# A change to a kernel

A Trainium2 kernel in raw Bass. Each change is traced through the code before it is run; then its result is given, and at the end why.

## The inputs

From the reference program:

~~~python
D_MODEL = 1024
BATCH = 1
SEQ = 256
DEPTH = 1
GRID_W = 64
HEAD_DIM = 64
N_HEADS_DIL = 8
N_HEADS_NA = 8
WIDTH_DIL = N_HEADS_DIL * HEAD_DIM
WIDTH_NA = N_HEADS_NA * HEAD_DIM
DIL_PATTERNS = ((128, 1), (512, 4), (2048, 16))
QUERY_BLOCK = 64
NA_ROWS_MAX = 8
NA_COLS = 16
T5_BUCKETS = 32
T5_MAX_DISTANCE = 1024
D_FF = 2816
CONV_WIDTH = 3
RMS_EPS = 1e-6
IN_SPLITS = (WIDTH_DIL, WIDTH_DIL, WIDTH_DIL, WIDTH_NA, WIDTH_NA, WIDTH_NA, D_MODEL, D_MODEL)
IN_COLS = sum(IN_SPLITS)
DEPTH_2 = 2
MOBA_HEADS = 8
MOBA_BLOCK = 256
MOBA_TOPK = 3
SB_HEADS = 8
MLA_HEADS = 8
MLA_Q_LORA = 256
MLA_KV_LORA = 128
MLA_NOPE = 64
MLA_ROPE = 32
MLA_V = 64
MLA_QK = MLA_NOPE + MLA_ROPE
ROPE_THETA = 500000.0
PARTIAL_ROT = HEAD_DIM // 4
Q_BLOCK = 128
N_BRANCH = 3
BRANCH_W = 512
N_SUB = 3
EPS = 1e-6
MOBA_W = MOBA_HEADS * HEAD_DIM
SB_W = SB_HEADS * HEAD_DIM
SPLIT_1 = 3 * MOBA_W
SPLIT_2 = SPLIT_1 + 3 * SB_W
SPLIT_3 = SPLIT_2 + MLA_Q_LORA
SPLIT_4 = SPLIT_3 + MLA_KV_LORA
def setup_inputs(seed=0):
    out = dict(first_inputs(seed))
    for name, value in second_inputs(seed + 1).items():
        if name != "x":
            out[name + "_2"] = value
    return out
def setup_inputs(seed=0):
    import zlib
    import numpy as np
    out = dict(_drawn_inputs(seed))
    spreads = {}
    factors = {'g_mix': 5.625, 'g_ffn': 3.05, 'conv_b': 5.983, 'mla_q_norm_2': 5.852}
    for name, (base, spread) in spreads.items():
        noise = np.random.default_rng([zlib.crc32(name.encode()), seed]).standard_normal(out[name].shape)
        drawn = base * np.exp(spread * noise) if base else spread * noise
        out[name] = __import__('jax').numpy.asarray(drawn.astype(out[name].dtype))
    for name, factor in factors.items():
        out[name] = (out[name] * factor).astype(out[name].dtype)
    return out
~~~

## The kernel

This version passes the check below. Parts that the changes do not touch are left out, as marked.

~~~python
from contextlib import ExitStack
import numpy as np
import concourse.bass as bass
from concourse import mybir
F32 = mybir.dt.float32
F32R = mybir.dt.float32r
ACT = mybir.ActivationFunctionType
ALU = mybir.AluOpType
P = 128
SEQ = 256
D = 1024
KT = D // P
HEADS = 8
HD = 64
D_FF = 2816
FT = D_FF // P
# ... lines 17 to 19 left out
LAYERS = 2
# ... lines 21 to 25 left out
CH = 16 * P
RAW = 3
SPLIT = 3
# ... lines 29 to 36 stand in the diff
              + [f"branch.{n}.{h}" for n in range(2) for h in range(2)])
MIX_HEAD = ["moba." + n for n in QKV[:4]]
MIX_SLOTS = (["moba." + n for n in QKV[4:]] + ["sb." + n for n in QKV] + ["lat.0", "lat.1"]
# ... lines 40 to 52 left out
NAMES = chunk_names()
AT = {n: c for c, n in enumerate(NAMES)}
CHUNKS = len(NAMES)
def units_of(name):
    kind = name.split(".")[1]
    if kind in ("out", "down", "down0", "down2"):
# ... lines 59 to 66 stand in the diff
    kind = NAMES[unit[0]].split(".")[1]
    return kind in ("up", "up0", "up2", "branch") or (kind == "ukv" and unit[1] >= 2)
ADA_ONCE = 48
ADA_LAYER = 72
ADA_ALL = ADA_ONCE + LAYERS * ADA_LAYER
# ... lines 72 to 74 left out
    at = [-1] * ADA_START
# ... lines 76 to 94 left out
    at, out = 0, {}
# ... lines 96 to 103 left out
CCOL, NCCOL = columns(("ident", P), ("ones", P), ("causal", TRI))
# ... lines 105 to 111 left out
    def up(self, *labels, n=1):
        self.count += n
        for label in labels:
            self.seen[label] = self.count
        return self.sem, n
    def at(self, label):
        return self.sem, (1 if self.known is None else self.known[label])
def program(nc, d, known):
    with ExitStack() as ctx:
        def sb(name, shape, dt=F32, scope=ctx):
            return scope.enter_context(nc.sbuf_tensor(name, shape, dt))
        raw = sb("raw", [P, RAW, CH])
        sb("weight_shift", [P, 56])
        hi = [sb(f"hi{i}", [P, CH], F32R) for i in range(SPLIT)]
# ... lines 126 to 136 stand in the diff
        work_all = sb("work", [P, 4, 2 * SEQ])
        work = [work_all[:, i, :] for i in range(4)]
        par = sb("par", [P, NPCOL])
        lpar = sb("lpar", [P, LAYERS, NLCOL])
        con = sb("con", [P, NCCOL])
# ... lines 142 to 148 stand in the diff
        total_of_half = sb("total_of_half", [P, 2])
        factor = sb("factor", [P, 2])
        mn = sb("mn", [P, 2, 2])
# ... lines 152 to 164 stand in the diff
            br_lo = sb("br_lo", [P, 12, SEQ], F32R, scope)
            gates_a = sb("gates_a", [P, 12, SEQ], F32, scope)
            with ExitStack() as inner:
                gates_b = sb("gates_b", [P, 8, SEQ], F32, inner)
            lat = sb("lat", [P, 4, SEQ], F32, scope)
            lat_sq = sb("lat_sq", [P, 3, SEQ], F32, scope)
# ... lines 171 to 177 stand in the diff
            obr_lo = sb("obr_lo", [P, 8, SEQ], F32R, scope)
            ogates = sb("ogates", [P, 16, SEQ], F32, scope)
            bcon = sb("bcon", [P, NBCOL], F32, scope)
            bias = [sb(f"bias{i}", [P, 2 * SEQ], F32, scope) for i in range(3)]
        with ExitStack() as scope:
            ada_s = sb("ada_s", [P, ADA_START - NADA, D], F32, scope)
        lin = ctx.enter_context(nc.psum_tensor("lin", [P, 2, 512], F32))
        att = ctx.enter_context(nc.psum_tensor("att", [P, 4, 512], F32))
# ... lines 186 to 189 left out
        def signal(name):
            signals[name] = Signal(ctx.enter_context(nc.semaphore(name)), name, known)
            return signals[name]
# ... lines 193 to 202 left out
        s_mm, s_scored, s_turned, s_pv = signal("mm"), signal("scored"), signal("turned"), signal("pv")
        s_summed, s_rotated, s_across = signal("summed"), signal("rotated"), signal("across")
        s_hi, s_taken_a, s_silu = signal("hi"), signal("taken_a"), signal("silu")
        s_squared, s_r, s_h_hi, s_part_a = signal("squared"), signal("r"), signal("h_hi"), signal("part_a")
        s_whole, s_act_hi = signal("whole"), signal("act_hi")
        s_exped, s_pt_copied, s_logged, s_w = signal("exped"), signal("pt_copied"), signal("logged"), signal("w")
        s_o_hi, s_gated, s_conved, s_lat_hi = signal("o_hi"), signal("gated"), signal("conved"), signal("lat_hi")
        s_tanh, s_merged_hi = signal("tanh"), signal("merged_hi")
        s_lo, s_taken_v, s_ada_used, s_mods = signal("lo"), signal("taken_v"), signal("ada_used"), signal("mods")
        s_maxed, s_normed, s_o_taken, s_sp, s_d = (signal("maxed"), signal("normed"), signal("o_taken"),
                                                   signal("sp"), signal("d"))
# ... lines 214 to 219 stand in the diff
        ident = con[:, CCOL["ident"]]
        ones = con[:, CCOL["ones"]]
        def two(ap):
# ... lines 223 to 237 left out
            return at[:, 0:4, :], at[:, 4:8, :], at[:, 8:12, :].rearrange("p a t -> p (a t)").rearrange(
                "p (u n) -> p u n", u=2)
        m_qn, m_qr, m_kn, m_kr = ra[:, 0:4, :], ra[:, 4:6, :], ra[:, 6:10, :], ra[:, 10, :]
# ... lines 241 to 246 stand in the diff
            if tag == "out":
                return flat2(oa[:, 8:12, :])
# ... lines 249 to 263 left out
        def score_bank(heads, s):
            if heads[s][0] == "sb":
                return (att[:, 0, :], att[:, 1, :], pt[:])[(s - FIRST_SB) % 3]
            return att[:, s % 2, :]
        turned_at = [pt[:], nps[:], att[:, 0, :], att[:, 1, :]]
        def turned_tile(t):
# ... lines 270 to 275 stand in the diff
            return h if h < ADA_START else (h - ADA_START) % NADA
        def ada_buffer(h):
# ... lines 278 to 281 left out
        def _(eng):
            def load_chunk(c):
                if c >= RAW:
                    eng.wait_ge(*s_lo.at(c - RAW))
# ... lines 286 to 324 left out
        def _(eng):
            nc.gpsimd.memset(eps[:], EPS).then_inc(*s_eps_made.up("eps"))
# ... lines 327 to 356 left out
        def _(eng):
            mm = nc.tensor.matmul
# ... lines 359 to 362 left out
            def free_bank(unit):
                if unit == WIDE:
                    return bank_of(unit)
                if unit in BEFORE:
                    before = BEFORE[unit]
                    eng.wait_ge(*(s_taken_v if taken_by_vector(before) else s_taken_a).at(before))
                return lin[:, BANK[unit], :]
            def fm(name):
                c = AT[name]
                eng.wait_ge(*s_lo.at(c))
                out = free_bank((c, 0))
                s = c % SPLIT
                for j in range(2):
                    for t in range(KT):
                        b = slice((j * KT + t) * P, (j * KT + t + 1) * P)
                        ins = three(out[:, j * SEQ:(j + 1) * SEQ], hi[s][:, b], lo[s][:, b], h_hi[:, t, :],
                                    h_lo[:, t, :], t == 0, t == KT - 1)
# ... lines 380 to 385 stand in the diff
                    out = free_bank((c, 0))
                    outs.append(out)
                    for t in (0, 2, 1, 3, 4, 5, 6, 7):
                        if i == 0:
                            eng.wait_ge(*(s_h_hi_v if t in (2, 3) else s_h_hi).at((tag, t)))
# ... lines 391 to 399 stand in the diff
                        if i == 0:
# ... lines 401 to 407 stand in the diff
                outs = {}
                def first_part(name, tiles):
                    c = AT[name]
                    for t in tiles:
                        if name == one:
                            eng.wait_ge(*(s_h_hi_v if t in (2, 3, 6, 7) else s_h_hi).at((tag, t)))
                        for j in range(2):
                            b = slice((j * KT + t) * P, (j * KT + t + 1) * P)
                            o = outs[name][:, j * SEQ:(j + 1) * SEQ]
                            mm(o, hi[c % SPLIT][:, b], h_hi[:, t, :], start=t == 0 and j == 0, stop=False,
                               skip_group_check=True)
# ... lines 419 to 429 left out
                eng.wait_ge(*s_lo.at(AT[one]))
                outs[one] = free_bank((AT[one], 0))
                first_part(one, (0, 2, 1, 3))
                keep_busy(6, att[:, 2, :])
                first_part(one, (4, 6, 5, 7))
                second_part(one, range(4))
                eng.wait_ge(*s_lo.at(AT[two]))
                outs[two] = free_bank((AT[two], 0))
# ... lines 438 to 443 stand in the diff
                out = free_bank((c, 0))
                s = c % SPLIT
                for j in range(2):
                    for t in range(KT):
                        b = slice(t * SEQ, (t + 1) * SEQ)
                        ins = three(out[:, j * SEQ:(j + 1) * SEQ], h_hi[:, t, j * P:(j + 1) * P],
                                    h_lo[:, t, j * P:(j + 1) * P], hi[s][:, b], lo[s][:, b], t == 0, t == KT - 1)
                ins.then_inc(*s_mm.up((c, 0), c))
            def branch(name):
                l, _, n, half = name.split(".")
# ... lines 454 to 457 left out
                eng.wait_ge(*s_lo.at(c))
                s = c % SPLIT
                for part in range(2):
# ... lines 461 to 466 left out
                    ins.then_inc(*s_mm.up((c, part), *([c] if part else [])))
            def latent_q(name):
                c = AT[name]
                eng.wait_ge(*s_lat_lo.at(name[0]))
                eng.wait_ge(*s_lo.at(c))
                s = c % SPLIT
                for part in range(3):
# ... lines 474 to 479 left out
                    ins.then_inc(*s_mm.up((c, part), *([c] if part == 2 else [])))
            def latent_kv(name):
                c = AT[name]
                eng.wait_ge(*s_lo.at(c))
                s = c % SPLIT
                for part in range(4):
# ... lines 486 to 495 left out
                    ins.then_inc(*s_mm.up((c, part), *([c] if part == 3 else [])))
# ... lines 497 to 508 left out
            def by_rows(stage, count, a_hi, a_lo, ready):
# ... lines 510 to 519 left out
                for k in range(count - 2):
                    c = AT[f"{stage}.{k}"]
                    eng.wait_ge(*s_lo.at(c))
# ... lines 523 to 526 left out
                    ins.then_inc(*s_mm.up(c))
                for a in range(2):
                    for k in (count - 2, count - 1):
                        c = AT[f"{stage}.{k}"]
                        for kk in range(2):
                            if a == 0:
                                eng.wait_ge(*s_lo.at(c))
                                ready(2 * k + kk)
                            ins = one(k, kk, a)
                        if a == 1 and k == count - 2:
                            ins.then_inc(*s_mm.up(c))
                    ins.then_inc(*s_mm.up((stage, a), *([c] if a else [])))
            def out_proj(l):
                def ready(t):
                    if t % 2 == 0:
                        eng.wait_ge(*s_h.at((l + ".merged", t // 2)))
# ... lines 543 to 548 stand in the diff
                for _ in range(n):
                    mm(bank[:, 0:SEQ], ones, con[:, 0:SEQ], start=True, stop=True)
            def turn_tokens(tag, buf, a):
                for t in range(KT):
# ... lines 553 to 566 left out
            def scores(l, heads, *steps):
                products = []
                for s in steps:
# ... lines 570 to 593 left out
                    elif kind == "sb":
                        q, k, _ = qkv_of(l, kind)
# ... lines 596 to 598 left out
                    else:
                        q, k, _ = qkv_of(l, kind)
# ... lines 601 to 610 left out
            def turned(l, heads, s):
                kind, h = heads[s]
                w = work[s % 2]
                if kind == "sb":
                    eng.wait_ge(*s_sp.at((l, s)))
                    bank = score_bank(heads, s)
                    mm(bank[:, 0:SEQ], dcon[:, DCOL["neg_tri"]], w[:, 0:SEQ], start=False, stop=False,
                       skip_group_check=True)
                    mm(bank[:, P:SEQ], dcon[:, DCOL["neg_ones"]], w[:, SEQ:TRI], start=False, stop=True,
                       skip_group_check=True)
                    ins = mm(bank[:, SEQ:TRI], dcon[:, DCOL["neg_tri"]], w[:, SEQ:TRI], start=False, stop=True,
                             skip_group_check=True)
                else:
                    eng.wait_ge(*s_normed.at((l, s)))
                    before = [i for i in range(s % 2, s, 2) if heads[i][0] != "sb"]
                    if before:
                        eng.wait_ge(*s_pt_copied.at((l, before[-1])))
# ... lines 628 to 636 left out
            def values(l, heads, s):
# ... lines 638 to 640 left out
                if h % 4 == 0:
                    if kind == "mla":
                        eng.wait_ge(*s_taken_v.at((AT[f"{l}.ukv"], 3)))
# ... lines 644 to 649 left out
                for u in range(2):
                    for i in range(2):
# ... lines 652 to 656 left out
                        else:
                            ins = mm(out[:, q0:SEQ], v[:, 1, cols], w[:, SEQ:2 * SEQ - q0], start=False, stop=True,
                                     skip_group_check=True)
# ... lines 660 to 668 left out
            def latent_sums(l):
# ... lines 670 to 673 left out
                mm(nps[:, SEQ:2 * SEQ], ones, sq[:, 2, :], start=True, stop=True).then_inc(*s_summed.up(l + ".lat"))
# ... lines 675 to 707 left out
            for k in range(2, FT):
                fm(f"o.up.{k}")
            down("o.down")
            eng.wait_ge(*s_dcon_in.at("dcon"))
            for l in map(str, range(LAYERS)):
# ... lines 713 to 719 stand in the diff
                rotary_moba(l, "q0")
                tm(f"{l}.moba.v0")
                rotary_moba(l, "k0")
                fm(f"{l}.moba.q1")
                mixing(l, MIX_HEADS, MIX_SLOTS, {
                    0: lambda: rotary_moba(l, "q1"), 2: lambda: rotary_moba(l, "k1"), 11: lambda: latent_sums(l),
                    12: lambda: rotary_mla(l, "k"), 14: lambda: rotary_mla(l, "q")})
                out_proj(l)
# ... lines 728 to 734 stand in the diff
            act = nc.scalar.activation
            def split(c):
                if c >= CHUNKS:
                    return
                eng.wait_ge(*s_arrived[c % RAW].at(c))
                if c >= SPLIT:
                    eng.wait_ge(*s_mm.at(c - SPLIT))
                act(hi[c % SPLIT][:], raw[:, c % RAW, :], ACT.Copy).then_inc(*s_hi.up(c))
            def log_exp():
                nc.scalar.preload_act_table_set("natural_log_exp_and_others")
            def root(tag, a, total_at, rest):
                nc.scalar.drain()
                act(factor[:, a:a + 1], total[:, a, total_at:total_at + 1], ACT.Ln, bias=rest, scale=1.0 / D)
                nc.scalar.drain()
                act(factor[:, a:a + 1], factor[:, a:a + 1], ACT.Exp, scale=-0.5).then_inc(*s_r.up((tag, a)))
            def split_half(c, part):
                if c >= CHUNKS:
                    return
                if part == 0:
                    eng.wait_ge(*s_arrived[c % RAW].at(c))
                    eng.wait_ge(*s_mm.at(c - SPLIT))
                cols = slice(part * HALF, (part + 1) * HALF)
                act(hi[c % SPLIT][:, cols], raw[:, c % RAW, cols], ACT.Copy).then_inc(
                    *s_hi.up(c if part else (c, 0)))
            def half_done(a):
                nc.scalar.drain()
                act(total_of_half[:, a:a + 1], total[:, a, 0:1], ACT.Identity, bias=eps[:, 0:1], scale=1.0 / D)
            def factor_of_result(tag, banks, a):
                eng.wait_ge(*s_mm.at((banks, a)))
                act(work[2 * a], att[:, 2 * a, :], ACT.Square, accum_out=total[:, a, 0:1]).then_inc(
# ... lines 765 to 782 left out
            def scaled_quarters(tag, buf):
                nc.scalar.drain()
# ... lines 785 to 788 left out
            def norms(post, banks, pre, buf, c):
# ... lines 790 to 794 left out
                if normed:
                    factor_of_result(post, banks, 1)
# ... lines 797 to 799 left out
            def h_first(tag, shift, mods, g):
                eng.wait_ge(*s_mods.at(mods))
                def from_x(out, t):
# ... lines 803 to 817 stand in the diff
                    from_x(turned_tile(t), t).then_inc(*s_whole.up((tag, t)))
            def h_start(tag, shift, mods, t0):
                eng.wait_ge(*s_mods.at((mods, t0)))
                for t in (t0, t0 + 1):
                    eng.wait_ge(*s_across.at((tag, t // 2)))
                    act(h_hi[:, t, :], across(t), ACT.Identity, bias=mod[:, shift + t:shift + t + 1],
                        scale=gain[:, t:t + 1]).then_inc(*s_h_hi.up((tag, t)))
            def whole_start(tag, shift, t0):
                for t in range(t0, t0 + 4):
                    if t == t0 + 2:
                        eng.wait_ge(*s_h_hi_v.at((tag, t0 + 3)))
                    eng.wait_ge(*s_across.at((tag, t // 2)))
                    act(turned_tile(t), across(t), ACT.Identity, bias=mod[:, shift + t:shift + t + 1],
                        scale=gain[:, t:t + 1]).then_inc(*s_whole.up((tag, t)))
            def take(name):
# ... lines 833 to 836 left out
                eng.wait_ge(*s_mm.at((c, 0)))
# ... lines 838 to 863 left out
            def take_latent_q(l, part):
                c = AT[l + ".uq"]
                eng.wait_ge(*s_mm.at((c, part)))
                out = m_qr if part == 0 else m_qn[:, 2 * part - 2:2 * part, :]
                act(out, two(lin[:, BANK[(c, part)], :]), ACT.Copy, scale=-MLA_QK ** -0.5).then_inc(
                    *s_taken_a.up((c, part)))
            def take_latent_k(l, part):
                c = AT[l + ".ukv"]
                eng.wait_ge(*s_mm.at((c, part)))
                act(m_kn[:, 2 * part:2 * part + 2, :], two(lin[:, BANK[(c, part)], :]), ACT.Copy).then_inc(
                    *s_taken_a.up((c, part)))
            def exps(l, heads, s):
                kind, h = heads[s]
                w = work[s % 2]
                if kind == "sb":
# ... lines 879 to 882 left out
                    nc.scalar.drain()
                    act(w, w, ACT.Exp, scale=-1.0)
                    nc.scalar.drain()
# ... lines 886 to 893 left out
            def turned(l, heads, s):
# ... lines 895 to 899 left out
                else:
                    n = TRI if kind in ("moba", "mla") else 2 * SEQ
                    eng.wait_ge(*s_turned.at((l, s)))
                    act(w[:, 0:n], turn_bank(s)[:, 0:n], ACT.Copy).then_inc(*s_pt_copied.up((l, s)))
            def o_first(l, s):
                n = s // 2
                eng.wait_ge(*s_pv.at((l, s)))
                act(branch_tiles(l)[0][:, n, :], att[:, 2 + n % 2, 0:SEQ], ACT.Copy).then_inc(*s_o_hi.up((l, n)))
            def merged_first(l, g):
                buf = oa if l == "o" else rb
                eng.wait_ge(*s_merged.at((l, g)))
                act(m_hi[:, g:g + 2, :], buf[:, g:g + 2, :], ACT.Copy, scale=0.5).then_inc(*s_merged_hi.up((l, g)))
# ... lines 912 to 937 left out
                    for f in late.get(s, []):
                        f()
# ... lines 940 to 946 stand in the diff
            eng.wait_ge(*s_cond_in.at(0))
            act(cs[:], cs[:], ACT.Silu).then_inc(*s_silu.up(0))
            eng.wait_ge(*s_x_in.at("x"))
            eng.wait_ge(*s_eps_made.at("eps"))
            log_exp()
            for a in range(2):
                act(att[:, 2:4, :], two(x[:, a, :]), ACT.Square, accum_out=total[:, a, 0:1])
                root("norm1", a, 0, eps[:, 0:1])
                nc.scalar.drain()
# ... lines 956 to 974 left out
            def act_first(k):
                eng.wait_ge(*s_glu.at(k))
                act(act_hi[:, k, :], work[2 + k % 2][:, SEQ:2 * SEQ], ACT.Copy).then_inc(*s_act_hi.up(k))
            for k in range(FT):
                c = AT[f"o.up.{k}"]
                eng.wait_ge(*s_mm.at((c, 0)))
# ... lines 981 to 989 left out
                act(work[2 + k % 2][:, 0:SEQ], work[k % 2][:, SEQ:2 * SEQ], ACT.Gelu_apprx_tanh).then_inc(
                    *s_gated.up(("o.up", k)))
            eng.wait_ge(*s_cond_b_in.at(1))
            act(cs[:], cs[:], ACT.Silu).then_inc(*s_silu.up(1))
# ... lines 994 to 1000 left out
            factor_of_x("0.pre0", "norm3", 0)
            factor_of_x("norm3", "down", 1)
            factor_of_x("0.pre0", "norm3", 1)
            scaled_quarters("0.pre0", flat_f)
            for l in map(str, range(LAYERS)):
# ... lines 1006 to 1011 stand in the diff
                down(l + ".down0")
                norms(l + ".post0", l + ".down0", l + ".pre1", flat_f, AT[f"{l}.moba.k0"])
# ... lines 1014 to 1018 left out
                def square_q():
                    nc.scalar.drain()
                    act(lat_sq[:, 0:2, :], lat[:, 0:2, :], ACT.Square).then_inc(
                        *s_squared.up((l + ".lat", 0)))
                def square_kv():
                    nc.scalar.drain()
                    act(lat_sq[:, 2, :], lat[:, 2, :], ACT.Square).then_inc(
                        *s_squared.up((l + ".lat", 1)))
                def latent_r():
# ... lines 1028 to 1030 left out
                    nc.scalar.drain()
                    act(rs[:], rs[:], ACT.Exp, scale=-0.5).then_inc(*s_r.up(l + ".lat"))
                def latent_first():
                    eng.wait_ge(*s_lat.at(l))
                    act(lat_hi, lat[:, 0:3, :], ACT.Copy).then_inc(*s_lat_hi.up(l))
                def tanh_of(k):
                    out = gate_tiles(l, 2 * k, 2)
                    nc.scalar.drain()
# ... lines 1039 to 1049 left out
                for k in range(2):
                    split(AT[f"{l}.out.{k}"] + SPLIT)
                norms(tag, l + ".out", l + ".pre2", rb[:, 0:8, :], AT[f"{l}.up2.1"])
# ... lines 1053 to 1058 stand in the diff
                down(l + ".down2")
                if l == "0":
                    norms("0.post2", "0.down2", "1.pre0", flat_f, AT["1.up0.1"])
# ... lines 1062 to 1065 left out
        def _(eng):
            ve = nc.vector
            tt, ts, stt = ve.tensor_tensor, ve.tensor_scalar, ve.scalar_tensor_tensor
            ada_done = []
            def split(c):
# ... lines 1071 to 1073 left out
                tt(lo[c % SPLIT][:], raw[:, c % RAW, :], hi[c % SPLIT][:].bitcast(F32), ALU.subtract).then_inc(
                    *s_lo.up(c))
            def split_half(c, part):
# ... lines 1077 to 1080 left out
                tt(lo[c % SPLIT][:, cols], raw[:, c % RAW, cols], hi[c % SPLIT][:, cols].bitcast(F32),
                   ALU.subtract).then_inc(*s_lo.up(c if part else (c, 0)))
# ... lines 1083 to 1093 left out
            def shift_and_gain(tag, a, b, g, out):
                assert a + 16 <= len(ada_done)
                ve.drain()
                tt(mod[:, a:a + 16], ada_out[:, a:a + 16], b, ALU.add)
                ve.drain()
                stt(out, mod[:, a + 8:a + 16], 1.0, g, ALU.add, ALU.mult).then_inc(*s_mods.up(tag))
                ve.drain()
            def start_gain(t0):
                assert len(ada_done) >= 8 + 2 * t0
                both = slice(0, 16)
                ve.drain()
                tt(two(mod[:, both])[:, :, t0:t0 + 4], two(ada_out[:, both])[:, :, t0:t0 + 4],
                   two(par[:, PCOL["b_ada"]][:, both])[:, :, t0:t0 + 4], ALU.add)
                ve.drain()
                stt(gain[:, t0:t0 + 4], mod[:, 8 + t0:12 + t0], 1.0, par[:, PCOL["g_mix"]][:, t0:t0 + 4], ALU.add,
                    ALU.mult).then_inc(*s_mods.up(("o.0", t0)))
                ve.drain()
            def h_start(tag, t0):
                for t in (t0 + 2, t0 + 3):
                    eng.wait_ge(*s_across.at((tag, t // 2)))
                    ts(h_hi[:, t, :], across(t), gain[:, t:t + 1], mod[:, t:t + 1], ALU.mult, ALU.add).then_inc(
                        *s_h_hi_v.up((tag, t)))
            def rest_of_start(tag, t0):
                for t in range(t0, t0 + 4):
                    eng.wait_ge(*s_whole.at((tag, t)))
                    tt(h_lo[:, t, :], turned_tile(t), h_hi[:, t, :].bitcast(F32), ALU.subtract).then_inc(
# ... lines 1120 to 1125 left out
            def layer_post(l, s):
                a = ADA_ONCE + ADA_LAYER * int(l) + 24 * s + 16
                assert a + 8 <= len(ada_done)
                ve.drain()
                tt(mod[:, a:a + 8], ada_out[:, a:a + 8], lpar[:, int(l), 24 * s + 16:24 * s + 24], ALU.add)
                ve.drain()
# ... lines 1132 to 1134 left out
                ve.drain()
                ts(out, out, 1.0 if s == 1 else 0.5, None, ALU.mult).then_inc(*s_mods.up(f"row {l}.post{s}"))
            def gate_of(a, tag):
                assert a + 8 <= len(ada_done)
                ve.drain()
                tt(mod[:, a:a + 8], ada_out[:, a:a + 8], par[:, PCOL["b_ada"]][:, a:a + 8], ALU.add).then_inc(
                    *s_mods.up("row " + tag))
            def modulated(tag, g):
                shift = {"norm1": 0, "norm2": 24}.get(tag)
                if shift is None:
                    shift = ADA_ONCE + ADA_LAYER * int(tag[0]) + 24 * int(tag[-1])
                def from_x(out, t):
# ... lines 1147 to 1154 stand in the diff
                    if t in (0, 1, 2, 3):
# ... lines 1156 to 1162 stand in the diff
                normed = tag[1] == "."
                if normed and n == 0:
                    eng.wait_ge(*s_squared.at((tag, a)))
                else:
                    eng.wait_ge(*s_mm.at((banks, a)))
                ins = tt(by_token(buf)[:, a, part], att[:, 2 * a + n, :], row_of(tag)[:, part], ALU.mult)
                if normed and n:
                    ins.then_inc(*s_z.up((tag, a)))
            def plus(tag, buf, a, normed):
                ve.drain()
# ... lines 1173 to 1191 left out
            def scaled_x(tag, buf, a):
                buf = by_token(buf)
                eng.wait_ge(*s_r.at((tag, a)))
                if a == 0:
                    ts(buf[:, 0, :], x[:, 0, :], factor[:, 0:1], None, ALU.mult).then_inc(*s_part_v.up((tag, 0)))
                    return
                for q in (1, 3):
                    part = slice(q * SEQ, (q + 1) * SEQ)
                    ts(buf[:, 1, part], x[:, 1, part], factor[:, 1:2], None, ALU.mult).then_inc(
# ... lines 1201 to 1211 left out
            def largest(l, heads, s):
# ... lines 1213 to 1216 left out
                for t in range(2):
                    if kind in ("dil", "na"):
                        cols, add = slice(t * SEQ, (t + 1) * SEQ), bias[s % 3]
                    else:
                        cols, add = slice(t * P, (2 * t + 1) * P), con[:, CCOL["causal"]]
# ... lines 1222 to 1228 left out
            def normed(l, heads, s):
# ... lines 1230 to 1234 left out
                ve.drain()
# ... lines 1236 to 1257 left out
            def merge(l, name, part, last):
# ... lines 1259 to 1270 left out
                else:
                    stt(g, g, 1.0, y, ALU.add, ALU.mult).then_inc(*s_taken_v.up((c, part)))
                    ve.drain()
# ... lines 1274 to 1276 left out
            def merged_second(l, at):
                buf = oa if l == "o" else rb
                eng.wait_ge(*s_merged_hi.at((l, at)))
                stt(m_lo[:, at:at + 2, :], buf[:, at:at + 2, :], 0.5, m_hi[:, at:at + 2, :].bitcast(F32), ALU.mult,
                    ALU.subtract).then_inc(*s_h.up((l + ".merged", at // 2)))
            def take_v(l):
                c = AT[l + ".ukv"]
                for u in range(2):
                    eng.wait_ge(*s_mm.at((c, 2 + u)))
                    ve.tensor_copy(m_v[:, u, :], lin[:, BANK[(c, 2 + u)], :]).then_inc(*s_taken_v.up((c, 2 + u)))
            def rotate_moba(l, n):
# ... lines 1288 to 1290 left out
                ve.drain()
                tt(turn[:], two(rotary_bank(n)), over(dcon[:, DCOL["sin_p"]], 2), ALU.mult)
                tt(dst, dst, over(dcon[:, DCOL["cos_p"]], 2), ALU.mult)
                ve.drain()
                tt(dst, dst, turn[:], ALU.add).then_inc(*s_rot.up((l, n)))
            def rotate_mla_k(l):
# ... lines 1297 to 1299 left out
                ve.drain()
                tt(m_kr, lat[:, 3, :], turn[:, 0, :], ALU.add).then_inc(*s_rot.up((l, "mla k")))
            def rotate_mla_q(l):
# ... lines 1303 to 1305 left out
                ve.drain()
                tt(m_qr, m_qr, turn[:], ALU.add).then_inc(*s_rot.up((l, "mla")))
            def latents(l):
# ... lines 1309 to 1314 left out
                ve.drain()
            def latents_second(l):
                eng.wait_ge(*s_lat_hi.at(l))
                tt(lat_lo, lat[:, 0:3, :], lat_hi.bitcast(F32), ALU.subtract).then_inc(*s_lat_lo.up(l))
# ... lines 1319 to 1346 left out
            def second_of(k, stage, a):
                ve.tensor_copy(act_hi[:, k, :], a)
                ve.drain()
                tt(act_lo[:, k, :], a, act_hi[:, k, :].bitcast(F32), ALU.subtract).then_inc(*s_act.up((stage, k)))
# ... lines 1351 to 1360 stand in the diff
            def conv_glu(k):
                c = AT[f"o.up.{k}"]
                eng.wait_ge(*s_conved.at(k))
                for j in (1, 0):
                    at = PCOL["conv"].start + 8 * k + 4 * j
                    u = work[k % 2][:, j * SEQ:(j + 1) * SEQ]
                    p = bank_of((c, 0))[:, j * SEQ:(j + 1) * SEQ]
                    stt(u[:, 1:SEQ], p[:, 0:SEQ - 1], par[:, at:at + 1], u[:, 1:SEQ], ALU.mult, ALU.add)
                    ve.drain()
                    ins = stt(u[:, 0:SEQ - 1], p[:, 1:SEQ], par[:, at + 2:at + 3], u[:, 0:SEQ - 1], ALU.mult, ALU.add)
                    ins.then_inc(*(s_taps.up(k) if j else s_taken_v.up((c, 0))))
# ... lines 1372 to 1374 left out
                ve.drain()
                eng.wait_ge(*s_gated.at(("o.up", k)))
                w = work[2 + k % 2]
                tt(w[:, SEQ:2 * SEQ], w[:, 0:SEQ], work[k % 2][:, 0:SEQ], ALU.mult).then_inc(*s_glu.up(k))
                ada(c)
            def act_second(k):
                eng.wait_ge(*s_act_hi.at(k))
                tt(act_lo[:, k, :], work[2 + k % 2][:, SEQ:2 * SEQ], act_hi[:, k, :].bitcast(F32),
                   ALU.subtract).then_inc(*s_act.up(("o.down", k)))
# ... lines 1384 to 1403 left out
            ve.drain()
            mixing("o", ONCE_HEADS, "dil.v0", ONCE_SLOTS, {12: [lambda: gate_of(16, "out")]})
            eng.wait_ge(*s_lpar_in.at("lpar"))
            ts(half_b[:], lpar[:, :, LCOL["b_gate"]], 0.5, None, ALU.mult).then_inc(*s_halved.up("0", "1"))
# ... lines 1408 to 1428 left out
            def final_norm(a):
                eng.wait_ge(*s_r.at(("norm3", a)))
                for half in range(1 + a):
                    part = slice(half * 512, half * 512 + D // (1 + a))
                    stt(x[:, a, part], x[:, a, part], factor[:, a:a + 1], last_row[:, part], ALU.mult, ALU.mult).then_inc(
                        *s_x.up(("norm3", a, half) if a else ("norm3", a)))
            eng.wait_ge(*s_last_in.at("g"))
            eng.wait_ge(*s_row_in.at("down"))
# ... lines 1437 to 1648 left out
~~~

## The check

Each version is built for the chip and then run in the instruction-level simulator with its race detector on. The run must end, and the outputs must be finite and agree with the reference within bounds. A version can fail by a data race, a semaphore race, a deadlock, NaN or inf, wrong values, a read of memory that it has not written, or a refusal by the build. The simulator fills memory that was never written with NaN and refuses most reads of bytes that still belong to an earlier tile.

## Change 1, to the kernel above

~~~diff
--- before.py
+++ after.py
@@ -29,8 +29,8 @@
 NADA = 3
 TRI = 3 * P
 HALF = CH // 2
-BR_SHIFT = 72
 IN_STEP = 56
+H_APART = KT * SEQ + P
 QKV = ["q0", "k0", "v0", "q1", "k1", "v1"]
 ONCE_HEAD = ["dil." + n for n in QKV[:3]]
 ONCE_SLOTS = (["dil." + n for n in QKV[3:]] + ["na." + n for n in QKV] + [f"gate.{k}" for k in range(8)]
@@ -59,8 +59,9 @@
         return 0
     return {"branch": 2, "uq": 3, "ukv": 4}.get(kind, 1)
 UNITS = [(c, part) for c, n in enumerate(NAMES) for part in range(units_of(n))]
+BOTH = [f"{l}.up{s}.{k}" for l in range(LAYERS) for s in (0, 2) for k in range(2, FT)]
 WIDE = (AT["o.up.2"], 0)
-TURNS = [u for u in UNITS if u != WIDE]
+TURNS = [u for u in UNITS if u != WIDE and NAMES[u[0]] not in BOTH]
 BANK = {u: i % 2 for i, u in enumerate(TURNS)}
 BEFORE = {u: TURNS[i - 2] for i, u in enumerate(TURNS) if i >= 2}
 def taken_by_vector(unit):
@@ -126,11 +127,11 @@
         lo = [sb(f"lo{i}", [P, CH], F32R) for i in range(SPLIT)]
         ada_w = [sb(f"ada_w{i}", [P, D]) for i in range(NADA)]
         x = sb("x", [P, 2, D])
-        sb("h_shift", [P, 72])
-        h_parts = [sb("h_hi", [P, KT * SEQ + IN_STEP], F32R)]
+        gain = sb("gain", [P, 2 * 8 + LAYERS * 24])
+        eps = sb("eps", [P, 1])
+        h_all = sb("h", [P, 2 * H_APART], F32R)
+        h_parts = [h_all[:, at:at + KT * SEQ + IN_STEP] for at in (0, H_APART)]
         ada_out = sb("ada_out", [P, ADA_ALL])
-        eps = sb("eps", [P, 1])
-        h_parts.append(sb("h_lo", [P, KT * SEQ + IN_STEP], F32R))
         sb("work_shift", [P, 16])
         h_hi, h_lo = (h[:, 0:KT * SEQ].rearrange("p (t n) -> p t n", t=KT) for h in h_parts)
         m_hi, m_lo = (h[:, IN_STEP:].rearrange("p (t n) -> p t n", t=KT) for h in h_parts)
@@ -142,7 +143,6 @@
         dcon = sb("dcon", [P, NDCOL])
         cs = sb("cs", [P, D])
         mod = ada_out
-        gain = sb("gain", [P, 2 * 8 + LAYERS * 24])
         post_gain = sb("post_gain", [P, LAYERS * 24])
         half_b = sb("half_b", [P, LAYERS, 24])
         total = sb("total", [P, 2, 2])
@@ -152,13 +152,13 @@
         den = sb("den", [P, 2, 2])
         rden = sb("rden", [P, 2, 2])
         with ExitStack() as scope:
+            sb("act_shift", [P, IN_STEP], F32, scope)
             act_hi = sb("act_hi", [P, FT, SEQ], F32R, scope)
             act_lo = sb("act_lo", [P, FT, SEQ], F32R, scope)
             flat_f = sb("flat_f", [P, KT, SEQ], F32, scope)
             ffn_row = sb("ffn_row", [P, D], F32, scope)
             last_row = sb("last_row", [P, D], F32, scope)
         with ExitStack() as scope:
-            sb("br_shift", [P, BR_SHIFT], F32, scope)
             ra = sb("ra", [P, 15, SEQ], F32, scope)
             rb = sb("rb", [P, 12, SEQ], F32, scope)
             br_hi = sb("br_hi", [P, 12, SEQ], F32R, scope)
@@ -171,7 +171,6 @@
             turn = sb("turn", [P, 2, SEQ], F32, scope)
             rs, lat_hi, lat_lo = turn, br_hi[:, 8:11, :], br_lo[:, 8:11, :]
         with ExitStack() as scope:
-            sb("obr_shift", [P, BR_SHIFT], F32, scope)
             oa = sb("oa", [P, 12, SEQ], F32, scope)
             ob = sb("ob", [P, 12, SEQ], F32, scope)
             obr_hi = sb("obr_hi", [P, 8, SEQ], F32R, scope)
@@ -214,6 +213,7 @@
         s_part_v, s_h, s_x = signal("part_v"), signal("h"), signal("x_made")
         s_z, s_scaled, s_h_hi_v = signal("z"), signal("scaled"), signal("h_hi_v")
         s_glu = signal("glu")
+        s_gate_sum, s_halves = signal("gate_sum"), signal("halves")
         s_act, s_taps, s_merged, s_rot, s_lat = (signal("act_made"), signal("taps"), signal("merged"), signal("rot"),
                                                  signal("lat_made"))
         s_lat_lo, s_halved = signal("lat_lo"), signal("halved")
@@ -241,6 +241,9 @@
         m_v = ra[:, 11:15, :].rearrange("p a t -> p (a t)").rearrange("p (u n) -> p u n", u=2)
         def values_of(l, kind):
             return m_v if kind == "mla" else qkv_of(l, kind)[2]
+        def both_parts(t):
+            at = IN_STEP + t * SEQ
+            return h_all[:, 0:2 * H_APART].rearrange("p (a n) -> p a n", a=2)[:, :, at:at + SEQ]
         def by_token(ap):
             return ap.rearrange("p a t -> p (a t)").rearrange("p (u n) -> p u n", u=2)
         def row_of(tag):
@@ -270,6 +273,10 @@
             return work[t // 2][:, t % 2 * SEQ:(t % 2 + 1) * SEQ]
         def across(t):
             return turned_at[t // 2][:, t % 2 * SEQ:(t % 2 + 1) * SEQ]
+        def both_banks(k):
+            return att[:, 2:4, :] if k % 2 == 0 else lin[:]
+        def stage_h(tag):
+            return (m_hi, m_lo) if tag[2:] in ("pre0", "pre2") else (h_hi, h_lo)
         def bank_of(unit):
             return att[:, 2, :] if unit == WIDE else lin[:, BANK[unit], :]
         def ada_slot(h):
@@ -380,6 +387,7 @@
                 ins.then_inc(*s_mm.up((c, 0), c))
             def fm_first(tag, *names):
                 outs = []
+                h1, h2 = stage_h(tag)
                 for i, name in enumerate(names):
                     c = AT[name]
                     eng.wait_ge(*s_lo.at(c))
@@ -391,9 +399,9 @@
                         for j in range(2):
                             b = slice((j * KT + t) * P, (j * KT + t + 1) * P)
                             o = out[:, j * SEQ:(j + 1) * SEQ]
-                            mm(o, hi[c % SPLIT][:, b], h_hi[:, t, :], start=t == 0 and j == 0, stop=False,
+                            mm(o, hi[c % SPLIT][:, b], h1[:, t, :], start=t == 0 and j == 0, stop=False,
                                skip_group_check=True)
-                            mm(o, lo[c % SPLIT][:, b], h_hi[:, t, :], start=False, stop=False, skip_group_check=True)
+                            mm(o, lo[c % SPLIT][:, b], h1[:, t, :], start=False, stop=False, skip_group_check=True)
                 for i, name in enumerate(names):
                     c = AT[name]
                     for t in (4, 5, 6, 7, 0, 1, 2, 3):
@@ -401,7 +409,7 @@
                             eng.wait_ge(*s_h.at((tag, t)))
                         for j in range(2):
                             b = slice((j * KT + t) * P, (j * KT + t + 1) * P)
-                            ins = mm(outs[i][:, j * SEQ:(j + 1) * SEQ], hi[c % SPLIT][:, b], h_lo[:, t, :], start=False,
+                            ins = mm(outs[i][:, j * SEQ:(j + 1) * SEQ], hi[c % SPLIT][:, b], h2[:, t, :], start=False,
                                      stop=t == 3, skip_group_check=True)
                     ins.then_inc(*s_mm.up((c, 0), c))
             def fm_start(tag, one, two):
@@ -438,6 +446,20 @@
                 first_part(two, (0, 1, 2, 3, 4, 5, 6, 7))
                 second_part(one, range(4, KT)).then_inc(*s_mm.up((AT[one], 0), AT[one]))
                 second_part(two, range(KT)).then_inc(*s_mm.up((AT[two], 0), AT[two]))
+            def both(stage, k):
+                c = AT[f"{stage}.{k}"]
+                eng.wait_ge(*s_lo.at(c))
+                for before in ((0, 1) if k == 3 else (k - 2,) if k > 3 else ()):
+                    eng.wait_ge(*s_taken_v.at((AT[f"{stage}.{before}"], 0)))
+                out = both_banks(k)
+                s = c % SPLIT
+                for j in range(2):
+                    for t in range(KT):
+                        b = slice((j * KT + t) * P, (j * KT + t + 1) * P)
+                        mm(out[:, j, :], hi[s][:, b], both_parts(t), start=t == 0, stop=False, skip_group_check=True)
+                        ins = mm(out[:, j, 0:SEQ], lo[s][:, b], m_hi[:, t, :], start=False, stop=t == KT - 1,
+                                 skip_group_check=True)
+                ins.then_inc(*s_mm.up((c, 0), c))
             def tm(name):
                 c = AT[name]
                 eng.wait_ge(*s_lo.at(c))
@@ -543,6 +565,8 @@
                 by_rows(l + ".out", 4, m_hi, m_lo, ready)
             def down(stage):
                 def ready(t):
+                    if t == 0 and stage[0] != "o":
+                        eng.wait_ge(*s_taken_v.at((AT[f"{stage.replace('down', 'up')}.{FT - 2}"], 0)))
                     eng.wait_ge(*s_act.at((stage, t)))
                 by_rows(stage, FD, act_hi, act_lo, ready)
             def keep_busy(n, bank=lin[:, 0, :]):
@@ -713,7 +737,7 @@
                 into_h(l + ".pre0", flat_f, 8 if l == "0" else 5, 8 if l == "0" else 4)
                 fm_first(l + ".pre0", f"{l}.up0.0", f"{l}.up0.1")
                 for k in range(2, FT):
-                    fm(f"{l}.up0.{k}")
+                    both(f"{l}.up0", k)
                 down(l + ".down0")
                 into_h(l + ".pre1", flat_f, 5, 4)
                 fm_first(l + ".pre1", f"{l}.moba.q0", f"{l}.moba.k0")
@@ -728,7 +752,7 @@
                 into_h(l + ".pre2", rb[:, 0:8, :], 5, 4)
                 fm_first(l + ".pre2", f"{l}.up2.0", f"{l}.up2.1")
                 for k in range(2, FT):
-                    fm(f"{l}.up2.{k}")
+                    both(f"{l}.up2", k)
                 down(l + ".down2")
         @block.scalar
         def _(eng):
@@ -803,15 +827,16 @@
                     eng.wait_ge(*s_across.at((tag, t // 2)))
                     return act(out, across(t), ACT.Identity, bias=mod[:, shift + t:shift + t + 1],
                                scale=gain[:, g + t:g + t + 1])
+                h1, _ = stage_h(tag)
                 for t in (0, 1):
-                    from_x(h_hi[:, t, :], t).then_inc(*s_h_hi.up((tag, t)))
+                    from_x(h1[:, t, :], t).then_inc(*s_h_hi.up((tag, t)))
                 for t in (6, 7):
                     from_x(turned_tile(t), t)
                 nc.scalar.drain()
                 for t in (4, 5, 6, 7):
                     if t < 6:
                         eng.wait_ge(*s_scaled.at((tag, t)))
-                    act(h_hi[:, t, :], turned_tile(t), ACT.Copy).then_inc(*s_h_hi.up((tag, t)))
+                    act(h1[:, t, :], turned_tile(t), ACT.Copy).then_inc(*s_h_hi.up((tag, t)))
                 for t in (0, 1, 2, 3):
                     if t == 2:
                         eng.wait_ge(*s_h_hi_v.at((tag, 3)))
@@ -940,7 +965,18 @@
             def silu_gate(stage, k):
                 c = AT[f"{stage}.{k}"]
                 eng.wait_ge(*s_mm.at((c, 0)))
-                act(work[2 + k % 2][:, 0:SEQ], lin[:, BANK[(c, 0)], 0:SEQ], ACT.Silu).then_inc(*s_gated.up((stage, k)))
+                w = work[2 + k % 2]
+                if k < 2:
+                    act(w[:, 0:SEQ], lin[:, BANK[(c, 0)], 0:SEQ], ACT.Silu).then_inc(*s_gated.up((stage, k)))
+                else:
+                    eng.wait_ge(*s_gate_sum.at((stage, k)))
+                    act(w[:, 0:SEQ], work[k % 2][:, 0:SEQ], ACT.Silu).then_inc(*s_gated.up((stage, k)))
+            def gate_half(stage, k):
+                c = AT[f"{stage}.{k}"]
+                eng.wait_ge(*s_mm.at((c, 0)))
+                for j in range(2):
+                    ins = act(work[k % 2][:, j * SEQ:(j + 1) * SEQ], both_banks(k)[:, j, SEQ:2 * SEQ], ACT.Copy)
+                ins.then_inc(*s_halves.up((stage, k)))
             def down(stage):
                 for k in range(FD - 2):
                     split(AT[f"{stage}.{k}"] + SPLIT)
@@ -1006,6 +1042,8 @@
                 h_first(l + ".pre0", ADA_ONCE + ADA_LAYER * int(l), l + ".0", 16 + 24 * int(l))
                 split((AT["0.up0.0"] if l == "0" else AT["1.up0.0"]) - 1 + SPLIT)
                 for k in range(FT):
+                    if k > 1:
+                        gate_half(l + ".up0", k)
                     silu_gate(l + ".up0", k)
                     split(AT[f"{l}.up0.{k}"] + SPLIT)
                 log_exp()
@@ -1053,6 +1091,8 @@
                 h_first(l + ".pre2", ADA_ONCE + ADA_LAYER * int(l) + 48, l + ".2", 16 + 24 * int(l) + 16)
                 split(AT[f"{l}.out.3"] + SPLIT)
                 for k in range(FT):
+                    if k > 1:
+                        gate_half(l + ".up2", k)
                     silu_gate(l + ".up2", k)
                     split(AT[f"{l}.up2.{k}"] + SPLIT)
                 log_exp()
@@ -1147,8 +1187,9 @@
                     eng.wait_ge(*s_across.at((tag, t // 2)))
                     return ts(out, across(t), gain[:, g + t:g + t + 1], mod[:, shift + t:shift + t + 1],
                               ALU.mult, ALU.add)
+                h1, h2 = stage_h(tag)
                 for t in (2, 3):
-                    from_x(h_hi[:, t, :], t).then_inc(*s_h_hi_v.up((tag, t)))
+                    from_x(h1[:, t, :], t).then_inc(*s_h_hi_v.up((tag, t)))
                 for t in (4, 5):
                     from_x(turned_tile(t), t).then_inc(*s_scaled.up((tag, t)))
                 for t in (4, 5, 6, 7, 0, 1, 2, 3):
@@ -1156,7 +1197,7 @@
                         eng.wait_ge(*s_whole.at((tag, t)))
                     else:
                         eng.wait_ge(*s_h_hi.at((tag, t)))
-                    tt(h_lo[:, t, :], turned_tile(t), h_hi[:, t, :].bitcast(F32), ALU.subtract).then_inc(
+                    tt(h2[:, t, :], turned_tile(t), h1[:, t, :].bitcast(F32), ALU.subtract).then_inc(
                         *s_h.up((tag, t)))
             def times(tag, banks, buf, a, n):
                 part = slice(n * 512, (n + 1) * 512)
@@ -1351,10 +1392,21 @@
             def swiglu(stage, to, k):
                 c = AT[f"{stage}.{k}"]
                 w = work[2 + k % 2]
-                eng.wait_ge(*s_gated.at((stage, k)))
-                tt(w[:, SEQ:2 * SEQ], w[:, 0:SEQ], lin[:, BANK[(c, 0)], SEQ:2 * SEQ], ALU.mult).then_inc(
-                    *s_taken_v.up((c, 0)))
+                if k < 2:
+                    eng.wait_ge(*s_gated.at((stage, k)))
+                    tt(w[:, SEQ:2 * SEQ], w[:, 0:SEQ], lin[:, BANK[(c, 0)], SEQ:2 * SEQ], ALU.mult).then_inc(
+                        *s_taken_v.up((c, 0)))
+                else:
+                    u, banks = work[k % 2], both_banks(k)
+                    eng.wait_ge(*s_halves.at((stage, k)))
+                    tt(u[:, 0:SEQ], banks[:, 0, 0:SEQ], u[:, 0:SEQ], ALU.add).then_inc(*s_gate_sum.up((stage, k)))
+                    tt(u[:, SEQ:2 * SEQ], banks[:, 1, 0:SEQ], u[:, SEQ:2 * SEQ], ALU.add).then_inc(
+                        *s_taken_v.up((c, 0)))
+                    ve.drain()
                 split(c + SPLIT)
+                if k > 1:
+                    eng.wait_ge(*s_gated.at((stage, k)))
+                    tt(w[:, SEQ:2 * SEQ], w[:, 0:SEQ], u[:, SEQ:2 * SEQ], ALU.mult)
                 ve.drain()
                 second_of(k, to, w[:, SEQ:2 * SEQ])
                 ada(c)
~~~

### Trace

**1. Hunks in order.**
- Constants: `BR_SHIFT` goes and `H_APART` = 2048+128 = 2176 comes.
- `BOTH` names the up0/up2 chunks with k=2..21 in both layers. They leave `TURNS`, and so `BANK` and `BEFORE`.
- `h_hi`/`h_lo` become slices of one `h_all` [128, 4352] F32R. `gain` and `eps` move.
- `act_shift` (56) is added; `br_shift` and `obr_shift` (72) are removed.
- New signals are `gate_sum` and `halves`.
- New helpers are `both_parts`, `both_banks` and `stage_h`.
- `fm_first`, `h_first` and `modulated` use the m view for pre0/pre2.
- PE gains `both` and a wait in `down`.
- ACT gains `gate_half` and a two-way `silu_gate`.
- Vector `swiglu` gets a second form for k≥2.

**2. h addresses.** The parts are `h_all[:, at:at+2104]` for at=0 and 2176. `m_hi[t]` starts at 56+256t and `m_lo[t]` at 2232+256t. `both_parts(t)` splits 4352 into 2×2176 and takes 56+256t for 256 columns. For t=0 that is 56..312, and for t=7 it is 1848..2104. It therefore names exactly `m_hi[t]` and `m_lo[t]`, and the padding is never read.

**3. Do pre0/pre2 write the view that is read?** `stage_h("0.pre0")` tests `tag[2:]`="pre0" and gives m. "0.pre1" and "norm2" give h. ACT writes `h1` for t=0,1,4..7, vector writes `h1` for 2,3, and vector writes all of `h2`. `fm_first` reads h1/h2, and `both` reads `both_parts` and `m_hi`. The moba chunks follow pre1 and still use h. Writer and reader agree in every printed stage.

**4. The arithmetic of `both`.** For each j, `hi` × [m_hi | m_lo] fills 512 fp32, one bank. `lo` × m_hi adds into columns 0:256. At t=0 the first matmul has start=True, clears bank j and overwrites 512 columns; every later one accumulates. Bank 0 holds the gate and bank 1 the up half. The wanted value is columns 0:256 plus 256:512.
- `gate_half` copies 256:512 of both banks into `work[k%2]`, and vector adds 0:256 of each bank.
- No vector instruction takes two PSUM inputs, of which the Trainium skill's PSUM page says the second is read as zeros.
- The moving size 512 is legal. The output is [128,512] and the moving operand [128,2,256], equal in count; whether the builder insists on equal rank is not shown.
- Columns 256:512 never get stop=True. The PSUM page says `last_mm` has no observable effect, and the group check is skipped.

**5. Banks, first trips.** Units k=0,1 lie in lin. k=2 takes att 2,3 with no bank wait. Who touched those banks before? The norm products are read by vector in `times`, and any ACT work there precedes `h_first`. `fm_first` has already waited for `s_h` on all t, made downstream of these. `across` uses pt, nps, att 0 and att 1. So k=2 is ordered.

k=3 takes both lin banks and waits for `taken_v` of 0 and 1. Each is incremented by the vector product that itself waited for `s_gated`, so ACT's read is covered too.

**6. Middle and last trips.** k=4 waits for `taken_v` of k=2, raised by the second add. The first add is ahead of it in vector's strict FIFO, and both are behind `halves`, which follows ACT's reads. k=21 waits for 19. `down` writes att, and its `ready(0)` waits for (up.20), the last att user; "0.down0" becomes "0.up0.20". The lin reads of k=21 precede `s_act` 21, for which `down` waits before ending. Then `moba.q0` waits only for up0.0 through `BEFORE`, but PE has already passed `s_act` 21.

ACT and vector never read one bank together: vector's adds sit behind `halves`. Does removing units alter bank parity? Each stage loses 20 entries, an even number, so other assignments stay.

**7. Deadlock?** For k, ACT runs: mm(k), halves(k), wait gate_sum(k), gated(k), hi(c+3). Vector runs: wait halves(k), gate_sum(k), taken_v(k), wait hi(c+3), lo(c+3), wait gated(k). ACT reaches hi(c+3) needing only gate_sum(k), already given, and mm(c). PE's k+1 needs lo from swiglu(k-2) and taken_v(k-1). No cycle appears, including at k=2, where lo predates the loop.

**8. work buffers.** `gate_half(k)` overwrites `work[k%2]`, whose up half is read by the product of swiglu(k-2). `taken_v(k-2)` is raised before that product, so PE's wait does not cover it. Does anything else? For k=4, ACT has already run `silu_gate(3)`, which waited for gate_sum(3). Vector issues that after swiglu(2), past its product and `ve.drain()`. That closes it.

For k=2 and k=3, `work[0]` and `work[1]` last held turned tiles, read by vector before `s_h`; mm(up.0) follows all of `s_h`. `silu_gate(k)` writes `work[2+k%2]` after gate_sum(k), past swiglu(k-2) entirely. Vector's adds are followed by a drain before `u` is reread. After the loop, `factor_of_result` writes `work[0]` and `work[2]` behind `s_mm` of down, which is behind every `s_act`.

**9. Old and new users of h memory.** Pre2 writes m, which `out_proj` read; the norm waits for its `s_mm`. Pre1 writes h over m after down0, later on PE than all `both` calls. Both are ordered by the product's completion.

**10. Space and overlays.** The common part goes from 72+2104+1+2104+64 = 4345 to 64+1+4352 = 4417 floats, +72. The branch scopes lose 72, net zero. The act scope gains 72+56 but is 15,416 floats against the branch scope's at least 18,432 (72 tiles of 256). `ada_s` rises 288 bytes; its slots now begin on tile multiples of `oa`, so each touches no tile it did not touch before.

act tensors move by 128 floats against ra/rb. `ffn_row` now spans 13368..14392 and `last_row` 14392..15416 from the branch start. `last_row` reaches one further `gates_a` tile (15360), and `ffn_row` reaches bcon in the once scope (14336 on). The DMA waits for these rows are left out, so this stays unresolved. A wait on the whole preceding stage would cover it.

**11. Weighing.** No printed line yields a fault. The riskiest new access is ACT's overwrite of `work[k%2]`, closed by `eng.wait_ge(*s_gate_sum.at((stage, k)))` of the preceding k. Residual risks are the shifted rows against unseen DMA waits, a possible race, and the rank of the moving operand. The forecast is that the version passes.

Verdict before the run: it passes the check (chance of passing: 77 in 100).

### Result

The version passed the check. It also gave the right result on a Trainium2 chip.

## Why change 1 passed

A near version failed with a data race:

~~~text
PsumBankConflict: PSUM bank conflict (core 0): PE WRITE(att) and the earlier Activation READ(att) both use PSUM bank 4, partitions 0-31, and nothing orders them: the earlier instruction is Activation instruction #385 and engine PE is only synchronized with Activation instructions through #384.
Prior Instruction I-13619 : ACT Activation wait:S[mm]>=88 out=[dt.float32@work_set:[[2048, 128], [1, 256]]] in=[dt.float32@att_set+1280:[[2048, 128], [1, 256]], 0, 1, 0] func=ActivationFunctionType.Copy 
[cut]
~~~

From that version to this one:

~~~diff
--- before.py
+++ after.py
@@ -566,4 +566,6 @@
             def down(stage):
                 def ready(t):
+                    if t == 0 and stage[0] != "o":
+                        eng.wait_ge(*s_taken_v.at((AT[f"{stage.replace('down', 'up')}.{FT - 2}"], 0)))
                     eng.wait_ge(*s_act.at((stage, t)))
                 by_rows(stage, FD, act_hi, act_lo, ready)
~~~

The easiest place to break is the hand-over of the `att` banks from `both` to `down`. For even k, `both_banks(k)` is `att[:, 2:4, :]`. These units left `TURNS`, so `free_bank` no longer guards them. Inside the loop `both` waits for `taken_v` of k-2. At k=21 that reaches 19, and nothing there covers k=20. `down` then writes `att`.

Its other printed waits are too early for k=20. `s_act` at t=0 comes from `swiglu` of k=0, and `s_lo` of the first down chunk comes from `split(c + SPLIT)` in `swiglu` of k=19.

The added line waits for `FT - 2` = 20 before the first product. That `taken_v` follows both adds, which sit behind `eng.wait_ge(*s_halves.at((stage, k)))`, so ACT's copies are covered too.

The near version lacks only this wait and its `if`. Its message names an ACT Copy of 256 columns at `att_set+1280`, which is 2·512+256: `gate_half` with j=0 reading `att[:, 2, 256:512]`. PE was ordered only through Activation #384, one short of #385. The pair is likely `gate_half` of k=20 and the first `down` product that writes `att[:, 2, :]`.

The rule that two engines must be ordered on one bank and quadrant is stated by the message and by the Trainium skill's PSUM page.

The trace in hindsight. The forecast was right. Step 6 decided it: `ready(0)` waits for up.20, "the last att user". Step 11 instead ranks the overwrite of `work[k%2]` as riskiest, while the near run failed at the bank hand-over.

Step 7 is false in "needing only gate_sum(k), already given, and mm(c)": ACT's `split` also waits for `s_arrived`. That load waits for `s_lo` of c, given earlier, so no cycle follows.

Step 10 left the shifted `ffn_row` and `last_row` open because their DMA waits are left out, and step 4 left the rank of the moving operand open. The pass settles both for the build and the simulator. The chip run gave the right result.

To carry over. When matmul units leave a shared bank rotation and get hand-written waits, check the last user of each bank against the next stage that writes it, since a k-2 wait inside the loop leaves the last two trips uncovered; here the second-to-last, k=20, is the one in `att`.
